# A change to a kernel

A Trainium2 kernel in raw Bass. Each change is traced through the code before it is run; then its result is given, and at the end why.

## The inputs

From the reference program:

~~~python
D_MODEL = 1024
BATCH = 1
SEQ = 512
DEPTH = 1
GRID_W = 64
CTX_LEN = 256
MIX_W = D_MODEL
GDN_W = MIX_W // 2
GDN_DK = 128
GDN_DV = 128
GDN_HEADS = GDN_W // GDN_DV
SSM_W = MIX_W - GDN_W
SSM_HEADDIM = 64
SSM_HEADS = SSM_W // SSM_HEADDIM
SSM_GROUPS = 2
SSM_STATE = 128
SHORT_CONV = 3
CHUNK = 64
D_FF = ((8 * D_MODEL // 3 + 127) // 128) * 128
FFN_CONV = 3
EPS = 1e-6
GDN_SPLITS = (GDN_HEADS * GDN_DK, GDN_HEADS * GDN_DK, GDN_HEADS * GDN_DV, GDN_W, 2 * GDN_HEADS, 2 * GDN_HEADS)
SSM_SPLITS = (SSM_W, SSM_W, SSM_GROUPS * SSM_STATE, SSM_GROUPS * SSM_STATE, 2 * SSM_HEADS)
IN_DIM = sum(GDN_SPLITS) + sum(SSM_SPLITS)
GDN_CONV_CH = 2 * GDN_HEADS * GDN_DK + GDN_HEADS * GDN_DV
SSM_CONV_CH = SSM_W + 2 * SSM_GROUPS * SSM_STATE
DEPTH_2 = 2
Q_BLOCK = 128
N_A = DEPTH_2 // 2
N_B = DEPTH_2 - N_A
ALPHA = (2.0 * DEPTH_2) ** 0.25
BETA = (8.0 * DEPTH_2) ** -0.25
A_HEAD_DIM = 64
A_HEADS = D_MODEL // A_HEAD_DIM
LORA_W = 64
LORA_A = 64
LORA_G = 128
def setup_inputs(seed=0):
    out = dict(first_inputs(seed))
    for name, value in second_inputs(seed + 1).items():
        if name != "x":
            out[name + "_2"] = value
    return out
def setup_inputs(seed=0):
    import zlib
    import numpy as np
    out = dict(_drawn_inputs(seed))
    spreads = {}
    factors = {'ctx': 3.745,
     'c_ctx': 5.155,
     'b_ada': 3.844,
     'norm1_g': 2.746,
     'gdn_norm_g': 6.624,
     'ssm_conv_b': 7.277,
     'ssm_D': 35.432,
     'ssm_norm_g': 4.793,
     'norm2_g': 3.63,
     'ffn_conv_b': 8.0,
     'a_w1_2': 8.0,
     'a_w2_2': 8.0,
     'a_a0_2': 7.003,
     'a_k_k_2': 19.452,
     'a_k_a_2': 5.488,
     'a_lnx_g_2': 5.904,
     'a_lnx_b_2': 8.0,
     'b_subln_g_2': 5.179}
    for name, (base, spread) in spreads.items():
        noise = np.random.default_rng([zlib.crc32(name.encode()), seed]).standard_normal(out[name].shape)
        drawn = base * np.exp(spread * noise) if base else spread * noise
        out[name] = jnp.asarray(drawn.astype(out[name].dtype))
    for name, factor in factors.items():
        out[name] = (out[name] * factor).astype(out[name].dtype)
    return out
~~~

## The kernel

This version passes the check below. Parts that the changes do not touch are left out, as marked.

~~~python
from collections import namedtuple
from contextlib import ExitStack
import numpy as np
import concourse.bass as bass
from concourse import mybir
F32 = mybir.dt.float32
ALU = mybir.AluOpType
ACT = mybir.ActivationFunctionType
AX = mybir.AxisListType
def named(**items):
    return namedtuple("Named", list(items))(**items)
class Program:
# ... lines 13 to 15 left out
P = 128
D = 1024
KD = D // P
SEQ = 512
CTX = 256
TOK = SEQ + CTX
# ... lines 22 to 25 left out
KF = DFF // P
# ... lines 27 to 31 left out
SUBLN_EPS = 1e-5
# ... lines 33 to 35 left out
NEG = -1e30
RING = 3
# ... lines 38 to 88 left out
def build(nc, t, out):
    g = Program(nc, t, out)
    with ExitStack() as ctx:
        def sb(name, n):
            return ctx.enter_context(nc.sbuf_tensor(name, [P, n], F32))
        def sem(name):
            return ctx.enter_context(nc.semaphore(name))
# ... lines 96 to 101 left out
        g.psum = ctx.enter_context(nc.psum_tensor("psum", [P, 4096], F32))
        g.banks = [g.psum[:, 512 * i:512 * (i + 1)] for i in range(8)]
# ... lines 104 to 107 left out
        g.acc_ready = sem("acc_ready")
        g.acc_free = sem("acc_free")
# ... lines 110 to 113 left out
        g.groups = 0
        g.order = weight_order()
        g.release, groups, adas = [], 0, 0
# ... lines 117 to 124 left out
        g.used = 0
        for stage in STAGES:
            stage(g)
def view(g, at, *shape):
    n = int(np.prod(shape))
    v = g.arena[:, at:at + n]
    assert at + n <= 35712, (at, n)
    if len(shape) == 2:
        v = v.rearrange("p (a b) -> p a b", b=shape[1])
    if len(shape) == 3:
        v = v.rearrange("p (a b c) -> p a b c", b=shape[1], c=shape[2])
    return v
def stage_sems(g, ctx, *names):
    g.stage_no += 1
    sems = {n: ctx.enter_context(g.nc.semaphore(f"{n}_{g.stage_no}")) for n in names}
    def clear():
        for x in sems.values():
            g.nc.gpsimd.sem_clear(x)
    ctx.callback(clear)
    return named(**sems)
def stream_weights(g, sp, chunks, ahead=RING):
    end = min(g.used + chunks + ahead, len(g.order))
    for n in range(g.loaded, end):
        if n >= RING:
            sp.wait_ge(*g.release[n - RING])
        name, i = g.order[n]
        src = g.t[name][i]
        sp.dma_start(g.slots[n % RING][:, 0:src.shape[1]], src).then_inc(g.landed[n % RING], 16)
    g.loaded = end
def chunk_at(g, pe, n, kt, cols):
    pe.wait_ge(g.landed[n % RING], 16 * (n // RING + 1))
    return g.slots[n % RING][:, 0:kt * cols].rearrange("p (k m) -> p k m", k=kt)
# ... lines 157 to 161 left out
        for off, rhs, width in parts:
# ... lines 163 to 169 left out
def bcast(ap, axis, shape):
    return ap.unsqueeze(axis).to_broadcast(shape)
# ... lines 172 to 178 left out
        sq = view(g, 12288, 2, TOK)
        inv = view(g, 12288 + 2 * TOK, TOK)
# ... lines 181 to 183 left out
        gain = view(g, 12288 + 3 * TOK + 32, KD, 2)
        small = view(g, SMALL_AT, KD, 32)
# ... lines 186 to 188 left out
            def _(sp):
                sp.dma_start(xc[:, :, :], g.t["xc"]).then_inc(s.inputs, 16)
                sp.dma_start(cv[:, :, :], g.t["cc"]).then_inc(s.inputs, 16)
                sp.dma_start(g.consts[:, :], g.t["consts"]).then_inc(s.inputs, 16)
                sp.dma_start(g.vecs[:, :], g.t["vecs"]).then_inc(s.inputs, 16)
                sp.dma_start(small[:, :, :], g.t["w_small"]).then_inc(s.inputs, 16)
                stream_weights(g, sp, 4)
                sp.wait_ge(s.inputs, 80)
# ... lines 197 to 252 left out
SMALL_AT = 35712 - 256
# ... lines 254 to 257 left out
    bank = g.banks[7]
# ... lines 259 to 266 left out
        mm = pe.transpose(g.banks[6][:, i * P:(i + 1) * P], staged[:, i * P:(i + 1) * P], g.c.ident)
# ... lines 268 to 270 left out
    turned = g.banks[6][:, :].rearrange("p (i j r) -> p i j r", i=4, j=4)[:, :, :, 0:2]
    bias = bcast(g.v.b_ada[:, 16 * part:16 * part + 16].rearrange("p (i j) -> p i j", j=4), 3, [P, 4, 4, 2])
# ... lines 273 to 278 left out
    for name, n, both, at in (("k", 4, 1, 4), ("v", 4, 1, 8), ("q", 4, 0, 0)):
        tiles += [(name, i, both, g.v.gdn_cw, 12, at + i, None) for i in range(n)]
    for name, n, both, at in (("xs", 4, 1, 0), ("B", 2, 1, 4), ("C", 2, 0, 6)):
# ... lines 282 to 290 left out
    small = view(g, SMALL_AT, KD, 32)
# ... lines 292 to 297 left out
        chunk0, group0 = g.used, g.groups
        with nc.Block() as block:
            @block.sync
            def _(sp):
                stream_weights(g, sp, 15, 1)
# ... lines 303 to 404 left out
class Chain:
    def __init__(self, eng, sem):
        self.eng, self.sem, self.n = eng, sem, 0
    def __call__(self, ins):
        ins.then_inc(self.sem, 1)
        self.n += 1
        self.eng.wait_ge(self.sem, self.n)
# ... lines 412 to 416 left out
VISIT = (tuple(range(NC)), tuple(reversed(range(NCX))) + tuple(reversed(range(NCX, NC))))
# ... lines 418 to 440 left out
        s = stage_sems(g, ctx, "sq", "sums", "var", "root", "inv", "spread", "unit", "turned", "copied", "taken", "small_v",
                       "small_a", "gates", "cum", "cum_exp", "tails")
        with nc.Block() as block:
            @block.sync
            def _(sp):
                pass
            @block.tensor
            def _(pe):
                def turn(j):
                    dst, src, c, n = jobs[j]
                    if src is k and c == 0:
                        pe.wait_ge(s.unit, 4)
                    if 3 <= j < 15:
                        pe.wait_ge(s.copied, j - 2)
                    if j >= 15:
                        pe.wait_ge(s.taken, j - 14)
                    for m in range(n):
                        mm = pe.transpose(g.banks[turn_banks[j % 3]][:, m * P:(m + 1) * P], src[:, m, c * P:(c + 1) * P],
                                          g.c.ident)
                    mm.then_inc(s.turned, 1)
# ... lines 461 to 615 left out
    tte, X, kde = view(g, 10240, 8, 64), view(g, 10752, 4, P), view(g, 11264, 2, 4, P)
    r0, r2 = g.slots[0], g.slots[2]
    wt = r0[:, 0:1024].rearrange("p (q b n) -> p q b n", q=2, b=8)
    S = [r0[:, 1024 + 1024 * i:2048 + 1024 * i].rearrange("p (b n) -> p b n", b=8) for i in (0, 1)]
# ... lines 620 to 653 left out
            def _(sp):
                pass
# ... lines 656 to 1142 left out
NORM_AT = 28160
# ... lines 1144 to 1146 left out
    mix, turned = view(g, 4096, 8, SEQ), view(g, 8192, 8, SEQ)
    sq, inv = view(g, 12288, 2, SEQ), view(g, 13312, 5, SEQ)
# ... lines 1149 to 1154 left out
            def _(sp):
                sp.dma_start(x[:, :, :], g.t["xc"][:, :, CTX:TOK]).then_inc(s.x_in, 16)
                stream_weights(g, sp, 0)
                sp.wait_ge(s.x_in, 16)
# ... lines 1159 to 1176 left out
            def _(act):
                for i in range(8):
                    act.wait_ge(s.taken, i + 1)
                    if i >= 2:
                        act.wait_ge(s.sums, i - 1)
                    act.activation(sq[:, i % 2, :], turned[:, i, :], ACT.Square).then_inc(s.sq, 1)
                for j in range(5):
                    act.wait_ge(s.var, j + 1)
                    act.activation(inv[:, j, :], inv[:, j, :], ACT.Sqrt).then_inc(s.root, 1)
# ... lines 1186 to 1216 left out
    total = chunks * per
    chunk0, group0 = g.used, g.groups
    with nc.Block() as block:
        @block.sync
        def _(sp):
            stream_weights(g, sp, chunks)
        @block.tensor
        def _(pe):
            group = group0
            for i in range(chunks):
                group = gemm(g, pe, chunk0 + i, group, kt, cols, [(0, lambda k: src[:, k, :], SEQ)])
        @block.vector
        def _(eng):
            for i in range(total):
                eng.wait_ge(g.acc_ready, group0 + i + 1)
                evict(eng, i, g.banks[2 * ((group0 + i) % 3)]).then_inc(g.acc_free, 1)
            eng.wait_ge(g.acc_free, group0 + total)
# ... lines 1234 to 1242 left out
        mm = pe.matmul(bank[32 * j:32 * j + 32, 0:P], g.c.ones[:, 0:32], rows[:, j * P:(j + 1) * P],
                       start=(k == 0), stop=(k == KD - 1), skip_group_check=True)
# ... lines 1245 to 1247 left out
        mm = pe.matmul(bank[:, j * P:(j + 1) * P], g.c.spread[:, j * P:(j + 1) * P], rows, start=True, stop=True)
    return mm
def feature_norm(g, src_at, dst_at, gain, bias, eps, centre, scale_shift=None):
    nc = g.nc
    src, dst = view(g, src_at, KD, SEQ), view(g, dst_at, KD, SEQ)
    sq, mean, inv = view(g, NORM_AT, 2, SEQ), view(g, NORM_AT + 1024, P), view(g, NORM_AT + 1536, P)
# ... lines 1254 to 1260 left out
            def _(sp):
                stream_weights(g, sp, 0)
# ... lines 1263 to 1329 left out
    chunk0, group0 = g.used, g.groups
# ... lines 1331 to 1340 left out
            def _(sp):
                stream_weights(g, sp, chunks)
            @block.tensor
            def _(pe):
                group = group0
                for i in range(chunks):
                    group = gemm(g, pe, chunk0 + i, group, KD, 512, [(0, lambda k: h[:, k, :], SEQ)])
# ... lines 1348 to 1396 left out
R_AT, K_AT, V_AT = 0, 4096, 8192
# ... lines 1398 to 1400 left out
def stage_rwkv_proj(g):
# ... lines 1402 to 1410 left out
    chunk0, group0 = g.used, g.groups
    mus = (0, 2, 3, 1, 4, 5)
    with ExitStack() as ctx:
        s = stage_sems(g, ctx, "lora_in", "xx", "mixed", "ksq", "kstat", "kroot", "kinv")
        with nc.Block() as block:
            @block.sync
            def _(sp):
                sp.dma_start(lora2, g.t["lora2"]).then_inc(s.lora_in, 16)
                stream_weights(g, sp, 7)
                sp.wait_ge(s.lora_in, 16)
            @block.tensor
            def _(pe):
                group = group0
# ... lines 1424 to 1430 left out
                for j in range(3):
                    pe.wait_ge(s.mixed, KD * (j + 1))
                    for i in (0, 1):
                        group = gemm(g, pe, chunk0 + 2 * j + i, group, KD, 512,
# ... lines 1435 to 1450 left out
            def _(act):
                for i in range(27):
# ... lines 1453 to 1457 left out
                    if i < 24:
                        ins = act.activation(outs[i // 8][:, i % 8, :], bank[:, :], ACT.Copy)
                    elif i == 24:
                        ins = act.activation(wa[0:64, :], bank[0:64, :], ACT.Tanh)
                    elif i == 25:
                        ins = act.activation(wa[64:128, :], bank[64:128, :], ACT.Copy)
                    else:
                        ins = act.activation(sg, bank[:, :], ACT.Sigmoid)
                    ins.then_inc(g.acc_free, 1)
                    if 8 <= i < 16:
# ... lines 1468 to 1470 left out
                        act.activation(ksq[:, (i - 8) % 7, :], outs[1][:, i - 8, :], ACT.Square,
                                       scale=g.v.k_k[:, i - 8:i - 7]).then_inc(s.ksq, 1)
# ... lines 1473 to 1497 left out
def stage_rwkv_mix(g):
# ... lines 1499 to 1516 left out
    psum = g.psum
# ... lines 1518 to 1525 left out
    def two_banks(first, step, lo, width, n):
        both = psum[:, :].rearrange("p (b n) -> p b n", b=8)[:, first:first + step + 1:step, :]
# ... lines 1528 to 1532 left out
    with ExitStack() as ctx:
# ... lines 1534 to 1541 left out
        with nc.Block() as block:
            @block.sync
            def _(sp):
                stream_weights(g, sp, 0)
# ... lines 1546 to 1573 left out
            def _(pe):
# ... lines 1575 to 1617 left out
                def turn(p, j):
                    if j == 0:
                        pe.wait_ge(s.ct, 2 * p + 2)
                    if j >= 2:
                        pe.wait_ge(s.tok, 4 * p + j - 1)
                    src = (bt, ks[:, p, :], vs[:, p, :], at_)[j]
                    for tile in range(4):
                        mm = pe.transpose(g.banks[j % 2][:, tile * P:(tile + 1) * P], src[:, tile * P:(tile + 1) * P],
                                          g.c.ident)
                    mm.then_inc(s.turn, 1)
# ... lines 1628 to 1791 left out
            def _(act):
                def gates(p):
# ... lines 1794 to 1798 left out
                    act.activation(kp1, bt, ACT.Identity, scale=g.v.k_a[:, p:p + 1],
                                   bias=oka[:, p:p + 1]).then_inc(s.kp1, 1)
# ... lines 1801 to 1822 left out
                def copy_turned(p, j):
                    act.wait_ge(s.turn, 4 * p + j + 1)
                    dst = (rb[p % 2][:, :, :, 64:128], rk[p % 2][:, :, :, 64:128], v_tok(p),
                           rhs[p % 2][:, :, :, 64:128])[j]
                    act.activation(dst, g.banks[j % 2][:, :].rearrange("p (t d n) -> p d t n", t=4, d=2),
                                   ACT.Copy).then_inc(s.tok, 1)
# ... lines 1829 to 1839 left out
                def square(p):
                    act.wait_ge(s.cen, p + 1)
                    act.activation(y2, y_of(p).rearrange("p t d n -> p (t d n)"), ACT.Square).then_inc(s.sq, 1)
                def root(p):
                    act.wait_ge(s.var, p + 1)
                    act.activation(yvar, yvar, ACT.Sqrt).then_inc(s.root, 1)
                def affine(p):
                    act.wait_ge(s.turned, p + 1)
                    act.activation(y2, g.banks[2][:, :], ACT.Identity, bias=g.v.lnx_b[:, p:p + 1],
                                   scale=g.v.lnx_g[:, p:p + 1]).then_inc(s.aff, 1)
# ... lines 1850 to 1885 left out
            def _(dve):
# ... lines 1887 to 1891 left out
                def centre(p):
# ... lines 1893 to 1896 left out
                    dve.scalar_tensor_tensor(y, bcast(ysum, 2, [P, 8, 64]), -1.0 / 64, y,
                                             ALU.mult, ALU.add).then_inc(s.cen, 1)
                def variance(p):
                    dve.wait_ge(s.sq, p + 1)
                    dve.tensor_reduce(yvar, y2.rearrange("p (b n) -> p b n", b=8), AX.X, ALU.add).then_inc(s.red2, 1)
                    dve.wait_ge(s.red2, p + 1)
                    dve.tensor_scalar(yvar, yvar, 1.0 / 64, GN_EPS, ALU.mult, ALU.add).then_inc(s.var, 1)
                def unit(p):
                    y = y_of(p).rearrange("p t d n -> p (t d) n")
                    dve.wait_ge(s.root, p + 1)
                    dve.reciprocal(yvar, yvar).then_inc(s.rinv, 1)
                    dve.wait_ge(s.rinv, p + 1)
                    dve.tensor_tensor(y, y, bcast(yvar, 2, [P, 8, 64]), ALU.mult).then_inc(s.hat, 1)
                def add_bonus(p):
                    dve.wait_ge(s.aff, p + 1)
                    dve.tensor_tensor(y2, y2, vs[:, p, :], ALU.add).then_inc(s.plus, 1)
# ... lines 1913 to 1916 left out
                def sums(p):
                    dve.wait_ge(s.sig, 2 * p + 1)
                    dve.tensor_tensor_scan(ls, g.c.scan, sig, 0.0, ALU.mult, ALU.add).then_inc(s.cum, 1)
# ... lines 1920 to 1937 left out
                def scaled(p):
                    dve.wait_ge(s.agkk, p + 1)
                    dve.wait_ge(s.exp, 4 * p + 1)
                    dve.tensor_tensor(at_, at_, ep, ALU.mult).then_inc(s.prep, 1)
                    dve.wait_ge(s.exp, 4 * p + 3)
# ... lines 1943 to 1945 left out
                    dve.wait_ge(s.exp, 4 * p + 4)
# ... lines 1947 to 1960 left out
                def bonus(p):
                    dve.wait_ge(s.bsum, p + 1)
                    dve.wait_ge(s.turn, 4 * p + 3)
# ... lines 1964 to 1976 left out
                def carry(p):
                    dve.wait_ge(s.outs, 4 * p + 4)
                    r = view(g, R_AT + 512 * p, 4, 2, 64).rearrange("p t q n -> p q t n")
                    dve.tensor_tensor(r, r, two_banks(6, 1, 0, 64, P), ALU.add).then_inc(s.pr, 1)
                    dve.tensor_tensor(mi.rearrange("p (t q) n -> p q t n", q=2), two_banks(6, 1, 64, 64, P),
                                      eye64.unsqueeze(1).unsqueeze(1).to_broadcast([P, 2, 4, 64]),
                                      ALU.add).then_inc(s.pr, 1)
# ... lines 1984 to 1990 left out
                def state(p, c):
                    dve.wait_ge(s.step, 12 * p + 2 * c)
                    dve.scalar_tensor_tensor(G[:, c + 1, :], g.banks[6 + c % 2][:, 0:64], fstep[:, p, c:c + 1],
                                             hf[:, c, :], ALU.mult, ALU.add).then_inc(s.state, 1)
                dve.tensor_scalar(oka, g.v.k_a, -1.0, 1.0, ALU.mult, ALU.add).then_inc(s.once, 1)
# ... lines 1996 to 1998 left out
                for it in range(KD + 3):
# ... lines 2000 to 2013 left out
                    if on(d):
                        variance(d)
                    if on(b):
                        level(b, 2)
                    if on(a):
                        bonus_terms(a)
                        scaled(a)
                    if on(d):
                        unit(d)
# ... lines 2023 to 2050 left out
def residual_product(g, chunks, kt, cols, src):
    x = view(g, X_AT, KD, SEQ)
    def evict(dve, m, bank):
        return dve.scalar_tensor_tensor(x[:, m, :], x[:, m, :], ALPHA, bank[:, :], ALU.mult, ALU.add)
# ... lines 2055 to 2059 left out
def mlp(g):
    nc = g.nc
    x, hid, relu = view(g, X_AT, KD, SEQ), view(g, 0, KF2, SEQ), view(g, NORM_AT, 2, SEQ)
    chunk0, group0 = g.used, g.groups
    with ExitStack() as ctx:
        s = stage_sems(g, ctx, "squared")
        with nc.Block() as block:
            @block.sync
            def _(sp):
                stream_weights(g, sp, 8)
            @block.tensor
            def _(pe):
                group = group0
                for i in range(8):
                    group = gemm(g, pe, chunk0 + i, group, KD, 512, [(0, lambda k: x[:, k, :], SEQ)])
            @block.scalar
            def _(act):
                for i in range(KF2):
                    act.wait_ge(g.acc_ready, group0 + i + 1)
                    if i >= 2:
                        act.wait_ge(s.squared, i - 1)
                    act.activation(relu[:, i % 2, :], g.banks[2 * ((group0 + i) % 3)][:, :], ACT.Relu).then_inc(g.acc_free, 1)
            @block.vector
            def _(dve):
                for i in range(KF2):
                    dve.wait_ge(g.acc_free, group0 + i + 1)
                    dve.tensor_tensor(hid[:, i, :], relu[:, i % 2, :], relu[:, i % 2, :], ALU.mult).then_inc(s.squared, 1)
                dve.wait_ge(s.squared, KF2)
    g.used += 8
    g.groups += KF2
    residual_product(g, 8, KF2, P, hid)
def stage_ln0(g):
    layer_norm(g, 0)
def stage_ln1(g):
    layer_norm(g, 1)
def stage_ln2(g):
# ... lines 2096 to 2274 stand in the diff
                l4 = g.v.lam.rearrange("p (a b n) -> p a b n", a=2, b=2)
                chain(dve.tensor_tensor(lprod[:, :, :], l4[:, :, 0, :], l4[:, :, 1, :], ALU.mult))
                dve.tensor_reduce(lam[:, 0:2], lprod[:, :, :], AX.X, ALU.add).then_inc(s.lam, 1)
# ... lines 2278 to 2353 stand in the diff
    x = view(g, X_AT, KD, SEQ)
    with g.nc.Block() as block:
        @block.sync
        def _(sp):
            sp.dma_start(g.out, x[:, :, :]).then_inc(g.stored, 16)
# ... lines 2359 to 2366 stand in the diff
def col(v):
    return np.asarray(v).reshape(-1, P).T
def rows(v):
    v = np.asarray(v).reshape(1, -1)
    return np.broadcast_to(v, (P, v.shape[1]))
def layout(i):
    w_in = i["w_in"][0]
    o = [512 * n for n in range(4)] + [2048, 2056, 2064]
    small_cols = np.r_[2048:2052, 3600:3608, 2052:2056, 3608:3616, 2056:2064]
    q, k, v, zg = (w_in[:, a:a + 512] for a in o[:4])
    zs, xs, bc = w_in[:, 2064:2576], w_in[:, 2576:3088], w_in[:, 3088:3600]
    a_rows = lambda gdn, ssm: np.concatenate([gdn[0], ssm[0], gdn[1], ssm[1]])
    vec = dict(norm1_g=col(i["norm1_g"]), norm2_g=col(i["norm2_g"]), final_g=col(i["final_norm_g"]),
# ... lines 2380 to 2387 left out
               ssm_d=rows(i["ssm_D"]), lam=rows(i["b_lam_2"]))
# ... lines 2389 to 2395 left out
    return dict(
        xc=fm(np.concatenate([i["ctx"][0], i["x"][0]], 0)), cc=np.ascontiguousarray(cc.reshape(KD, P, 2).transpose(1, 0, 2)),
        vecs=np.ascontiguousarray(vecs), consts=const_matrices(), onehot=bucket_onehot(),
# ... lines 2399 to 2408 left out
def kernel(**inputs):
# ... lines 2410 to 2414 left out
    t["bias_line"] = nc.dram_tensor("bias_line", (8, 640), F32, kind="Internal").ap()
# ... lines 2416 to 2419 left out
    return np.ascontiguousarray(y.transpose(2, 1, 0).reshape(1, SEQ, D))
~~~

## The check

Each version is built for the chip and then run in the instruction-level simulator with its race detector on. The run must end, and the outputs must be finite and agree with the reference within bounds. A version can fail by a data race, a semaphore race, a deadlock, NaN or inf, wrong values, a read of memory that it has not written, or a refusal by the build. The simulator fills memory that was never written with NaN and refuses most reads of bytes that still belong to an earlier tile. The race detector takes semaphore waits and drains, with what follows from them, as order. Queue order serves between TensorE's matmuls and transposes, except in the row-tile case below; on another engine it does not order a compute instruction's write after an earlier compute instruction's read, whatever the distance. It also counts as data races, when nothing orders them, two engines on one PSUM bank and 32-partition quadrant, reads included; two matmuls from different row tiles of one tiling mode into one bank and quadrant; and two Pool instructions in which different Q7 cores both read or both write the same 16 partitions, the cores being counted from each operand's start partition. A wait on an engine's compute instruction covers its earlier compute instructions. Most reads of SBUF or PSUM bytes last written under another tensor's name are refused, padding included.

## Change 1, to the kernel above

~~~diff
--- before.py
+++ after.py
@@ -2096,179 +2096,77 @@
     layer_norm(g, 2)
 def stage_ln3(g):
     layer_norm(g, 3)
-Q_AT, BIAS_AT, REV_AT, O_AT = 0, 12288, 16384, 28160
+Q_AT, PROB_AT, REV_AT, O_AT = 0, 12288, 16384, 28160
+LAM_AT = 32256
 NH = 8
 SCALE = 64 ** -0.5
 def stage_qkv(g):
     nc = g.nc
     x = view(g, X_AT, KD, SEQ)
     q, k, v = view(g, Q_AT, KD, SEQ), view(g, K_AT, KD, SEQ), view(g, V_AT, 4, D)
-    chunk0, group0 = g.used, g.groups
-    with nc.Block() as block:
-        @block.sync
-        def _(sp):
-            stream_weights(g, sp, 6)
-        @block.tensor
-        def _(pe):
-            group = group0
-            for i in (0, 1):
-                group = gemm(g, pe, chunk0 + i, group, KD, 512, [(0, lambda k_: x[:, k_, :], SEQ)])
-            for i in (2, 3):
-                w = chunk_at(g, pe, chunk0 + i, KD, 512)
-                for c in range(4):
-                    if group >= 3:
-                        pe.wait_ge(g.acc_free, group - 2)
-                    for k_ in range(KD):
-                        mm = pe.matmul(g.banks[2 * (group % 3)][:, :], x[:, k_, c * P:(c + 1) * P], w[:, k_, :],
-                                       start=(k_ == 0), stop=(k_ == KD - 1))
-                    mm.then_inc(g.acc_ready, 1)
-                    group += 1
-            for i in (4, 5):
-                group = gemm(g, pe, chunk0 + i, group, KD, 512, [(0, lambda k_: x[:, k_, :], SEQ)])
-        @block.scalar
-        def _(act):
-            for i in range(24):
-                act.wait_ge(g.acc_ready, group0 + i + 1)
-                bank = g.banks[2 * ((group0 + i) % 3)]
-                if i < 8:
-                    ins = act.activation(k[:, i, :], bank[:, :], ACT.Copy)
-                elif i < 16:
-                    j, c = (i - 8) // 4, (i - 8) % 4
-                    ins = act.activation(v[:, c, 512 * j:512 * j + 512], bank[:, :], ACT.Copy)
-                else:
-                    ins = act.activation(q[:, i - 16, :], bank[:, :], ACT.Copy, scale=SCALE)
-                ins.then_inc(g.acc_free, 1)
-            act.wait_ge(g.acc_free, group0 + 24)
-    g.used += 6
-    g.groups += 24
-def stage_bias(g):
-    nc = g.nc
-    bias, rev = view(g, BIAS_AT, NH, SEQ), view(g, REV_AT, NH, SEQ)
-    onehot, table = view(g, O_AT, 640), view(g, O_AT + 640, 8)
-    line = view(g, O_AT + 648, 640)
+    rev = view(g, REV_AT, NH, SEQ)
+    onehot, table, line = view(g, O_AT, 640), view(g, O_AT + 640, 8), view(g, O_AT + 648, 640)
+    lam, lprod = view(g, LAM_AT, 4), view(g, LAM_AT + 4, 2, 64)
     rel = g.t["bias_line"]
     windows = bass.AP(tensor=rel.tensor, offset=0, ap=[[1, P], [640, NH], [1, SEQ]])
+    chunk0, group0 = g.used, g.groups
     with ExitStack() as ctx:
-        s = stage_sems(g, ctx, "tables", "line", "line_sb", "line_out", "rev", "flipped", "bias", "masked")
+        s = stage_sems(g, ctx, "tables", "line", "line_sb", "line_out", "rev", "masked", "chain", "lam", "lam_exp")
         with nc.Block() as block:
             @block.sync
             def _(sp):
                 sp.dma_start(onehot[0:32, :], g.t["onehot"]).then_inc(s.tables, 16)
                 sp.dma_start(table[0:32, :], g.t["rel_bias"]).then_inc(s.tables, 16)
-                stream_weights(g, sp, 0)
                 sp.wait_ge(s.line_sb, 2)
                 sp.dma_start(rel, line[0:NH, :]).then_inc(s.line_out, 16)
                 sp.wait_ge(s.line_out, 16)
                 sp.dma_start(rev[:, :, :], windows).then_inc(s.rev, 16)
+                stream_weights(g, sp, 6)
                 sp.wait_ge(s.rev, 16)
             @block.tensor
             def _(pe):
-                pe.wait_ge(s.tables, 32)
-                pe.matmul(g.banks[0][0:NH, :], table[0:32, :], onehot[0:32, 0:512], start=True, stop=True)
-                pe.matmul(g.banks[1][0:NH, 0:128], table[0:32, :], onehot[0:32, 512:640],
-                          start=True, stop=True).then_inc(s.line, 1)
-                pe.wait_ge(s.rev, 16)
-                pe.wait_ge(s.line_sb, 2)
-                for h in range(NH):
-                    if h >= 2:
-                        pe.wait_ge(s.bias, h - 1)
-                    pe.matmul(g.banks[h % 2][:, :], g.c.flip, rev[:, h, :], start=True, stop=True).then_inc(s.flipped, 1)
-            @block.scalar
-            def _(act):
-                act.wait_ge(s.line, 1)
-                act.activation(line[0:NH, 0:512], g.banks[0][0:NH, :], ACT.Copy).then_inc(s.line_sb, 1)
-                act.activation(line[0:NH, 512:640], g.banks[1][0:NH, 0:128], ACT.Copy).then_inc(s.line_sb, 1)
-                for h in range(NH):
-                    act.wait_ge(s.flipped, h + 1)
-                    act.activation(bias[:, h, :], g.banks[h % 2][:, :], ACT.Copy).then_inc(s.bias, 1)
-            @block.vector
-            def _(dve):
-                dve.wait_ge(s.bias, NH)
-                dve.memset(bias[0:64, :, 448:512], NEG).then_inc(s.masked, 1)
-                dve.wait_ge(s.masked, 1)
-def stage_attention(g):
-    nc = g.nc
-    q, k, v = view(g, Q_AT, KD, SEQ), view(g, K_AT, KD, SEQ), view(g, V_AT, 4, D)
-    bias, o = view(g, BIAS_AT, NH, SEQ), view(g, O_AT, NH, SEQ)
-    prob = [view(g, REV_AT + 1024 * b, 2, SEQ) for b in (0, 1)]
-    turned = [view(g, REV_AT + 2048 + 512 * b, 4, P) for b in (0, 1)]
-    small = view(g, REV_AT + 3072, 2, 8)
-    lam = view(g, REV_AT + 3088, 4)
-    lprod = view(g, REV_AT + 3092, 2, 64)
-    units = [(h, i) for h in range(NH) for i in range(4)]
-    n = len(units)
-    with ExitStack() as ctx:
-        s = stage_sems(g, ctx, "chain", "lam", "lam_exp", "scores", "scored", "max", "exp", "attn", "turned", "copied",
-                       "heads", "out")
-        with nc.Block() as block:
-            @block.sync
-            def _(sp):
-                stream_weights(g, sp, 0)
-            @block.tensor
-            def _(pe):
-                def scores(u):
-                    h, i = units[u]
-                    if u >= 2:
-                        pe.wait_ge(s.scored, 2 * (u - 1))
-                    for m in (0, 1):
-                        half = slice(64 * m, 64 * m + 64)
-                        mm = pe.matmul(g.banks[2 * (u % 2) + m][:, 0:(i + 1) * P], q[half, h, i * P:(i + 1) * P],
-                                       k[half, h, 0:(i + 1) * P], start=True, stop=True)
-                    mm.then_inc(s.scores, 1)
-                def turn(u):
-                    h, i = units[u]
-                    pe.wait_ge(s.attn, u + 1)
-                    if u >= 2:
-                        pe.wait_ge(s.copied, u - 1)
-                    for j in range(i + 1):
-                        mm = pe.transpose(g.banks[4 + u % 2][:, j * P:(j + 1) * P],
-                                          prob[u % 2][:, 0, j * P:(j + 1) * P], g.c.ident)
-                    mm.then_inc(s.turned, 1)
-                def values(u):
-                    h, i = units[u]
-                    pe.wait_ge(s.copied, u + 1)
-                    if i == 0 and h >= 2:
-                        pe.wait_ge(s.out, h - 1)
-                    for j in range(i + 1):
-                        mm = pe.matmul(g.banks[6 + h % 2][:, i * P:(i + 1) * P], v[:, j, h * P:(h + 1) * P],
-                                       turned[u % 2][:, j, :], start=(j == 0), stop=(j == i))
-                    mm.then_inc(s.heads, 1)
-                for u in range(n + 2):
-                    if u < n:
-                        scores(u)
-                    if 1 <= u <= n:
-                        turn(u - 1)
-                    if u >= 2:
-                        values(u - 2)
+                def bias_line():
+                    pe.wait_ge(s.tables, 32)
+                    pe.matmul(g.banks[6][0:NH, :], table[0:32, :], onehot[0:32, 0:512], start=True, stop=True)
+                    pe.matmul(g.banks[7][0:NH, 0:128], table[0:32, :], onehot[0:32, 512:640],
+                              start=True, stop=True).then_inc(s.line, 1)
+                group = group0
+                for i in (0, 1):
+                    group = gemm(g, pe, chunk0 + i, group, KD, 512, [(0, lambda k_: x[:, k_, :], SEQ)])
+                    if i == 0:
+                        bias_line()
+                for i in (2, 3):
+                    w = chunk_at(g, pe, chunk0 + i, KD, 512)
+                    for c in range(4):
+                        if group >= 3:
+                            pe.wait_ge(g.acc_free, group - 2)
+                        for k_ in range(KD):
+                            mm = pe.matmul(g.banks[2 * (group % 3)][:, :], x[:, k_, c * P:(c + 1) * P], w[:, k_, :],
+                                           start=(k_ == 0), stop=(k_ == KD - 1))
+                        mm.then_inc(g.acc_ready, 1)
+                        group += 1
+                for i in (4, 5):
+                    group = gemm(g, pe, chunk0 + i, group, KD, 512, [(0, lambda k_: x[:, k_, :], SEQ)])
             @block.scalar
             def _(act):
                 act.wait_ge(s.lam, 1)
                 act.activation(lam[:, 0:2], lam[:, 0:2], ACT.Exp).then_inc(s.lam_exp, 1)
-                def copy_out(u):
-                    h, i = units[u]
-                    act.wait_ge(s.turned, u + 1)
-                    if u >= 2:
-                        act.wait_ge(s.heads, u - 1)
-                    act.activation(turned[u % 2][:, 0:i + 1, :],
-                                   g.banks[4 + u % 2][:, 0:(i + 1) * P].rearrange("p (j n) -> p j n", n=P),
-                                   ACT.Copy).then_inc(s.copied, 1)
-                def head_out(h):
-                    act.wait_ge(s.heads, 4 * (h + 1))
-                    act.activation(o[:, h, :], g.banks[6 + h % 2][:, :], ACT.Copy).then_inc(s.out, 1)
-                for u in range(n + 1):
-                    if u < n:
-                        h, i = units[u]
-                        act.wait_ge(s.max, u + 1)
-                        for m in (0, 1):
-                            act.activation(prob[u % 2][:, m, 0:(i + 1) * P], prob[u % 2][:, m, 0:(i + 1) * P], ACT.Exp,
-                                           bias=small[:, u % 2, m:m + 1],
-                                           accum_out=small[:, u % 2, 2 + m:3 + m]).then_inc(s.exp, 1)
-                    if u >= 3 and (u - 3) % 4 == 3:
-                        head_out((u - 3) // 4)
-                    if u >= 1:
-                        copy_out(u - 1)
-                head_out(NH - 1)
-                act.wait_ge(s.out, NH)
+                for i in range(24):
+                    if i == 4:
+                        act.wait_ge(s.line, 1)
+                        act.activation(line[0:NH, 0:512], g.banks[6][0:NH, :], ACT.Copy).then_inc(s.line_sb, 1)
+                        act.activation(line[0:NH, 512:640], g.banks[7][0:NH, 0:128], ACT.Copy).then_inc(s.line_sb, 1)
+                    act.wait_ge(g.acc_ready, group0 + i + 1)
+                    bank = g.banks[2 * ((group0 + i) % 3)]
+                    if i < 8:
+                        ins = act.activation(k[:, i, :], bank[:, :], ACT.Copy)
+                    elif i < 16:
+                        j, c = (i - 8) // 4, (i - 8) % 4
+                        ins = act.activation(v[:, c, 512 * j:512 * j + 512], bank[:, :], ACT.Copy)
+                    else:
+                        ins = act.activation(q[:, i - 16, :], bank[:, :], ACT.Copy, scale=SCALE)
+                    ins.then_inc(g.acc_free, 1)
+                act.wait_ge(g.acc_free, group0 + 24)
             @block.vector
             def _(dve):
                 chain = Chain(dve, s.chain)
@@ -2278,76 +2176,196 @@
                 dve.wait_ge(s.lam_exp, 1)
                 chain(dve.tensor_tensor(lam[:, 2:3], lam[:, 1:2], lam[:, 0:1], ALU.subtract))
                 chain(dve.tensor_scalar(lam[:, 3:4], lam[:, 2:3], -LAMBDA_INIT, None, ALU.add))
-                def front(u):
-                    h, i = units[u]
-                    width = (i + 1) * P
-                    dve.wait_ge(s.scores, u + 1)
-                    if u >= 2:
-                        dve.wait_ge(s.turned, u - 1)
-                    for m in (0, 1):
-                        dve.tensor_tensor(prob[u % 2][:, m, 0:width], g.banks[2 * (u % 2) + m][:, 0:width],
-                                          bias[:, h, SEQ - width:SEQ], ALU.add).then_inc(s.scored, 1)
-                    dve.wait_ge(s.scored, 2 * (u + 1))
-                    chain(dve.tensor_reduce(small[:, u % 2, 0:2], prob[u % 2][:, :, 0:width], AX.X, ALU.max))
-                    dve.tensor_scalar(small[:, u % 2, 0:2], small[:, u % 2, 0:2], -1.0, None, ALU.mult).then_inc(s.max, 1)
-                def back(u):
-                    h, i = units[u]
-                    width = (i + 1) * P
-                    b = u % 2
-                    dve.wait_ge(s.exp, 2 * (u + 1))
-                    chain(dve.reciprocal(small[:, b, 4:6], small[:, b, 2:4]))
-                    chain(dve.tensor_scalar(small[:, b, 6:7], small[:, b, 5:6], lam[:, 3:4], None, ALU.mult))
-                    chain(dve.tensor_scalar(prob[b][:, 1, 0:width], prob[b][:, 1, 0:width], small[:, b, 6:7], None,
-                                            ALU.mult))
-                    dve.scalar_tensor_tensor(prob[b][:, 0, 0:width], prob[b][:, 0, 0:width], small[:, b, 4:5],
-                                             prob[b][:, 1, 0:width], ALU.mult, ALU.add).then_inc(s.attn, 1)
-                for u in range(n + 1):
-                    if u < n:
-                        front(u)
-                    if u >= 1:
-                        back(u - 1)
-def stage_subln(g):
+                dve.wait_ge(s.rev, 16)
+                dve.memset(rev[64:128, :, 448:512], NEG).then_inc(s.masked, 1)
+                dve.wait_ge(s.masked, 1)
+    g.used += 6
+    g.groups += 24
+def stage_attention(g):
     nc = g.nc
-    o, out = view(g, O_AT, NH, SEQ), view(g, Q_AT, KD, SEQ)
-    sq, inv = view(g, REV_AT, 2, SEQ), view(g, REV_AT + 1024, 2, SEQ)
-    gain = view(g, REV_AT + 2048, 1)
+    q, k, v = view(g, Q_AT, KD, SEQ), view(g, K_AT, KD, SEQ), view(g, V_AT, 4, D)
+    rev, o, out = view(g, REV_AT, NH, SEQ), view(g, O_AT, NH, 4, P), view(g, Q_AT, KD, SEQ)
+    prob = [view(g, PROB_AT + 1024 * b, 2, SEQ) for b in range(3)]
+    turned = [view(g, PROB_AT + 3072 + 512 * b, 4, P) for b in (0, 1)]
+    junk = view(g, REV_AT + 4096, P)
+    lam, gain = view(g, LAM_AT + 3, 1), view(g, LAM_AT + 4, 1)
+    units = [(h, i) for h in range(NH) for i in range(4)]
+    n = len(units)
+    top = view(g, LAM_AT + 8, n, 2)
+    sum0, sum1, ratio, coef, power, var = (view(g, LAM_AT + 8 + 2 * n + n * j, n) for j in range(6))
+    turns, early = {}, 23
+    for it in range(n + 2):
+        if it >= 2:
+            turns["unit", it - 2] = len(turns)
+        if early <= it < early + 4:
+            turns["head", it - early] = len(turns)
+    for h in range(4, NH):
+        turns["head", h] = len(turns)
     with ExitStack() as ctx:
-        s = stage_sems(g, ctx, "gain", "sq", "sums", "var", "root", "inv", "out")
+        s = stage_sems(g, ctx, "gain", "chain", "scores", "top", "max", "exp", "attn", "turned", "copied", "values", "sq",
+                       "oev", "var", "root", "rinv", "scaled")
         with nc.Block() as block:
             @block.sync
             def _(sp):
                 stream_weights(g, sp, 0)
             @block.tensor
             def _(pe):
-                for h in range(NH):
-                    pe.wait_ge(s.sq, h + 1)
-                    if h >= 2:
-                        pe.wait_ge(s.var, h - 1)
-                    pe.matmul(g.banks[h % 2][:, :], g.c.ones, sq[:, h % 2, :], start=True, stop=True).then_inc(s.sums, 1)
+                def scores(u):
+                    h, i = units[u]
+                    width = (i + 1) * P
+                    banks = [g.banks[2 * (u % 2) + m][:, 0:width] for m in (0, 1)]
+                    if u >= 2:
+                        pe.wait_ge(s.exp, 2 * (u - 1))
+                    for m in (0, 1):
+                        pe.matmul(banks[m], g.c.flip, rev[:, h, SEQ - width:SEQ], start=True, stop=False)
+                    for m in (0, 1):
+                        half = slice(64 * m, 64 * m + 64)
+                        pe.matmul(banks[m], q[half, h, i * P:(i + 1) * P], k[half, h, 0:width],
+                                  start=False, stop=True).then_inc(s.scores, 1)
+                def turn(u):
+                    h, i = units[u]
+                    t = turns["unit", u]
+                    pe.wait_ge(s.attn, u + 1)
+                    if t >= 2:
+                        pe.wait_ge(s.copied, t - 1)
+                    for j in range(i + 1):
+                        mm = pe.transpose(g.banks[4 + t % 2][:, j * P:(j + 1) * P],
+                                          prob[u % 3][:, 0, j * P:(j + 1) * P], g.c.ident)
+                    mm.then_inc(s.turned, 1)
+                def values(u):
+                    h, i = units[u]
+                    pe.wait_ge(s.copied, turns["unit", u] + 1)
+                    if i == 0 and h >= 2:
+                        pe.wait_ge(s.oev, h - 1)
+                        pe.wait_ge(s.sq, 4 * (h - 1))
+                    for j in range(i + 1):
+                        mm = pe.matmul(g.banks[6 + h % 2][:, i * P:(i + 1) * P], turned[u % 2][:, j, :],
+                                       v[:, j, h * P:(h + 1) * P], start=(j == 0), stop=(j == i))
+                    mm.then_inc(s.values, 1)
+                def turn_head(h):
+                    t = turns["head", h]
+                    pe.wait_ge(s.scaled, h + 1)
+                    pe.wait_ge(s.copied, t - 1)
+                    for i in range(4):
+                        mm = pe.transpose(g.banks[4 + t % 2][:, i * P:(i + 1) * P], o[:, h, i, :], g.c.ident)
+                    mm.then_inc(s.turned, 1)
+                for it in range(n + 3):
+                    if it < n:
+                        scores(it)
+                    if 2 <= it < n + 2:
+                        turn(it - 2)
+                    if early <= it < early + 4:
+                        turn_head(it - early)
+                    if it >= 3:
+                        values(it - 3)
+                for h in range(4, NH):
+                    turn_head(h)
             @block.scalar
             def _(act):
-                for h in range(NH):
-                    if h >= 2:
-                        act.wait_ge(s.sums, h - 1)
-                    act.activation(sq[:, h % 2, :], o[:, h, :], ACT.Square).then_inc(s.sq, 1)
-                    act.wait_ge(s.var, h + 1)
-                    act.activation(inv[:, h % 2, :], inv[:, h % 2, :], ACT.Sqrt).then_inc(s.root, 1)
+                def exponentials(u):
+                    h, i = units[u]
+                    width = (i + 1) * P
+                    act.wait_ge(s.max, u + 1)
+                    if u >= 3:
+                        act.wait_ge(s.turned, turns["unit", u - 3] + 1)
+                    for m, total in ((0, sum0), (1, sum1)):
+                        act.activation(prob[u % 3][:, m, 0:width], g.banks[2 * (u % 2) + m][:, 0:width], ACT.Exp,
+                                       bias=top[:, u, m:m + 1], accum_out=total[:, u:u + 1]).then_inc(s.exp, 1)
+                def copy_turned(u):
+                    h, i = units[u]
+                    t = turns["unit", u]
+                    act.wait_ge(s.turned, t + 1)
+                    if u >= 2:
+                        act.wait_ge(s.values, u - 1)
+                    act.activation(turned[u % 2][:, 0:i + 1, :],
+                                   g.banks[4 + t % 2][:, 0:(i + 1) * P].rearrange("p (j n) -> p j n", n=P),
+                                   ACT.Copy).then_inc(s.copied, 1)
+                def square(u):
+                    h, i = units[u]
+                    act.wait_ge(s.values, u + 1)
+                    if u >= 1:
+                        act.wait_ge(s.sq, u)
+                    act.activation(junk, g.banks[6 + h % 2][:, i * P:(i + 1) * P], ACT.Square,
+                                   accum_out=power[:, u:u + 1]).then_inc(s.sq, 1)
+                def root(half):
+                    act.wait_ge(s.var, half + 1)
+                    part = var[:, 16 * half:16 * half + 16]
+                    act.activation(part, part, ACT.Sqrt).then_inc(s.root, 1)
+                def head_out(h):
+                    t = turns["head", h]
+                    act.wait_ge(s.turned, t + 1)
+                    act.activation(out[:, h, :], g.banks[4 + t % 2][:, :], ACT.Copy, scale=gain).then_inc(s.copied, 1)
+                act.wait_ge(s.gain, 1)
+                for it in range(n + 3):
+                    if 2 <= it < n + 2:
+                        copy_turned(it - 2)
+                    if early <= it < early + 4:
+                        head_out(it - early)
+                    if it < n:
+                        exponentials(it)
+                    if it >= 3:
+                        square(it - 3)
+                    if it == 20:
+                        root(0)
+                root(1)
+                for h in range(4, NH):
+                    head_out(h)
+                act.wait_ge(s.copied, len(turns))
             @block.vector
             def _(dve):
+                chain = Chain(dve, s.chain)
                 dve.tensor_scalar(gain, g.v.subln, 1.0 - LAMBDA_INIT, None, ALU.mult).then_inc(s.gain, 1)
-                dve.wait_ge(s.gain, 1)
-                for h in range(NH):
-                    dve.wait_ge(s.sums, h + 1)
-                    if h >= 2:
-                        dve.wait_ge(s.out, h - 1)
-                    dve.tensor_scalar(inv[:, h % 2, :], g.banks[h % 2][:, :], 1.0 / P, SUBLN_EPS,
-                                      ALU.mult, ALU.add).then_inc(s.var, 1)
-                    dve.wait_ge(s.root, h + 1)
-                    dve.reciprocal(inv[:, h % 2, :], inv[:, h % 2, :]).then_inc(s.inv, 1)
-                    dve.wait_ge(s.inv, h + 1)
-                    dve.scalar_tensor_tensor(out[:, h, :], o[:, h, :], gain, inv[:, h % 2, :],
-                                             ALU.mult, ALU.mult).then_inc(s.out, 1)
-                dve.wait_ge(s.out, NH)
+                def maxima(u):
+                    h, i = units[u]
+                    both = g.psum[:, 1024 * (u % 2):1024 * (u % 2) + 1024].rearrange("p (m n) -> p m n", m=2)
+                    dve.wait_ge(s.scores, 2 * (u + 1))
+                    dve.tensor_reduce(top[:, u, :], both[:, :, 0:(i + 1) * P], AX.X, ALU.max).then_inc(s.top, 1)
+                    dve.wait_ge(s.top, u + 1)
+                    dve.tensor_scalar(top[:, u, :], top[:, u, :], -1.0, None, ALU.mult).then_inc(s.max, 1)
+                def difference(u):
+                    h, i = units[u]
+                    width = (i + 1) * P
+                    dve.wait_ge(s.exp, 2 * (u + 1))
+                    chain(dve.reciprocal(ratio[:, u:u + 1], sum1[:, u:u + 1]))
+                    chain(dve.scalar_tensor_tensor(coef[:, u:u + 1], ratio[:, u:u + 1], lam, sum0[:, u:u + 1],
+                                                   ALU.mult, ALU.mult))
+                    p0, p1 = prob[u % 3][:, 0, 0:width], prob[u % 3][:, 1, 0:width]
+                    dve.scalar_tensor_tensor(p0, p1, coef[:, u:u + 1], p0, ALU.mult, ALU.add).then_inc(s.attn, 1)
+                def head_in(h):
+                    dve.wait_ge(s.values, 4 * (h + 1))
+                    dve.tensor_copy(o[:, h, :, :], g.banks[6 + h % 2][:, :].rearrange("p (i e) -> p i e", i=4)).then_inc(s.oev, 1)
+                def variance(half):
+                    part = slice(16 * half, 16 * half + 16)
+                    dve.wait_ge(s.sq, 16 * (half + 1))
+                    chain(dve.scalar_tensor_tensor(var[:, part], sum0[:, part], SUBLN_EPS, sum0[:, part], ALU.mult, ALU.mult))
+                    dve.scalar_tensor_tensor(var[:, part], power[:, part], 1.0 / P, var[:, part],
+                                             ALU.mult, ALU.add).then_inc(s.var, 1)
+                def inverse(half):
+                    part = slice(16 * half, 16 * half + 16)
+                    dve.wait_ge(s.root, half + 1)
+                    dve.reciprocal(var[:, part], var[:, part]).then_inc(s.rinv, 1)
+                def scale(h):
+                    dve.wait_ge(s.rinv, h // 4 + 1)
+                    dve.wait_ge(s.oev, h + 1)
+                    dve.tensor_tensor(o[:, h, :, :], o[:, h, :, :], bcast(var[:, 4 * h:4 * h + 4], 2, [P, 4, P]),
+                                      ALU.mult).then_inc(s.scaled, 1)
+                for it in range(n + 4):
+                    if it < n:
+                        maxima(it)
+                    if 1 <= it <= n:
+                        difference(it - 1)
+                    if it >= 7 and it % 4 == 3:
+                        head_in((it - 7) // 4)
+                    if it == 20:
+                        variance(0)
+                    if it == 21:
+                        inverse(0)
+                    if 21 <= it < 25:
+                        scale(it - 21)
+                variance(1)
+                inverse(1)
+                for h in range(4, NH):
+                    scale(h)
 def stage_attention_out(g):
     residual_product(g, 2, KD, 512, view(g, Q_AT, KD, SEQ))
 def stage_store(g):
@@ -2359,8 +2377,8 @@
             sp.wait_ge(g.stored, 16)
 STAGES = [stage_norm1, stage_in_proj, stage_heads, stage_mixers, stage_mix, stage_out_proj, stage_norm2,
           stage_ffn_up, stage_ffn_down, stage_final_norm, stage_rwkv_proj, stage_rwkv_mix, stage_rwkv_out,
-          stage_ln0, mlp, stage_ln1, stage_qkv, stage_bias, stage_attention,
-          stage_subln, stage_attention_out, stage_ln2, mlp, stage_ln3, stage_store]
+          stage_ln0, mlp, stage_ln1, stage_qkv, stage_attention,
+          stage_attention_out, stage_ln2, mlp, stage_ln3, stage_store]
 def tiled(w, cols):
     k, n = w.shape
     return np.ascontiguousarray(w.reshape(k // P, P, n // cols, cols).transpose(2, 1, 0, 3).reshape(n // cols, P, -1))
~~~

### Trace

1. Hunks in order.
 - Constants: `BIAS_AT` becomes `PROB_AT` (12288); `LAM_AT = 32256` is new.
 - `stage_qkv` absorbs `stage_bias`: the tables, `line`, `rev`, banks 6 and 7 for the bias line, and the mask moved onto `rev[64:128, :, 448:512]`; it also takes the lambda chain from `stage_attention`.
 - `stage_attention`: the bias enters through a flip matmul into the score banks 0 to 3. There are three `prob` buffers, turns on banks 4 and 5, and values on banks 6 and 7 in token layout. ACT squares and DVE evicts those two banks. The subln work is folded in, with `top`, `sum0` to `var`, `junk`, and a `turns` table.
 - `STAGES` loses `stage_bias` and `stage_subln`.

2. Can `stage_qkv` deadlock, since SP waits `s.line_sb` before `stream_weights(g, sp, 6)`? The preceding stage streams with `ahead=RING`, so three chunks are already requested. PE needs only chunk 0 for groups 0 to 3; group 3 may need an earlier `acc_free`, which ACT supplies at i=0. Then `bias_line()` runs after `tables` reaches 32. ACT evicts i=0..3, and at i=4 waits `s.line`, which arrives. `line_sb` reaches 2, SP stores the line, waits 16, loads `rev`, then streams. ACT's first wait, `s.lam`, is met by DVE without PE. No cycle is present.

3. Bias-line banks: gemm uses 0, 2 and 4 through `2 * (group % 3)`, while the line uses 6 and 7. ACT reads them after `s.line`. They are disjoint from gemm.

4. Is the mask on the right half? The flip matmul sends partition p to 127-p, so `rev[64:128]` becomes rows 0..63, as the old `bias[0:64]` had. A zero times -1e30 is 0, so nothing becomes NaN. DVE waits `s.rev` 16 before the memset and waits `masked` after it. The values are right.

5. Arena: `prob` covers 12288..15360 and `turned` 15360..16384, where `rev` begins. `o` covers 28160..32256. The statistics start at 32264: 64 columns for `top`, then 192, ending at 32520. `lam` at `LAM_AT + 3` was written in `stage_qkv`; `gain` overwrites the dead `lprod`. `junk` is 20480..20608; `X_AT` stands in lines left out, so overlap with `x` cannot be decided here.

6. Algebra: `coef` = lam·sum0/sum1, so p0 holds sum0 times the attention. `var` = power/128 + eps·sum0², and its root divides out sum0 exactly. The gain is applied per feature after the transpose. The result agrees with the old formula.

7. Scores: for u=2, `pe.wait_ge(s.exp, 2)` means that both exps of unit 0 have read banks 0 and 1. The flip matmuls start each bank; the halves accumulate with `start=False`, each half into its own bank. `maxima` waits `2 * (u + 1)` and precedes the exp through `s.max`. These banks are ordered.

8. Turns: units 0..20 take t=0..20, it=23 gives unit 21 t=21 and head 0 t=22, unit 31 gets t=35, and head 7 gets t=39. PE and ACT issue the same sequence. `pe.wait_ge(s.copied, t - 1)` covers the copy of t-2 on the same bank. `exponentials(3)` waits `turned` for unit 0 before reusing `prob[0]`. These counts close.

9. Banks 6 and 7: PE writes in `values(u)`, ACT reads in `square(u)`, and DVE reads in `head_in(h)`. Is ACT's read of one quarter ordered against PE's write of the next quarter of the same bank? All four units of a head use `g.banks[6 + h % 2]`.
 - ACT it=3: `copy_turned(1)`, `exponentials(3)`, then `square(0)`, which waits `s.values` 1 and reads bank 6, columns 0:128.
 - PE it=4: `scores(4)` waits exp 6, which ends at `exponentials(2)`. `turn(2)` waits attn 3 and copied 1; attn 3 comes from `difference(2)`, again after exp 6. `values(1)` waits copied 2, from `copy_turned(1)`.
 - Every one of those ACT instructions precedes `square(0)`. DVE's own route to attn 3 also carries `maxima(3)`, which depends only on `scores(3)`, and that waits exp 4.
 So `values(1)` writes bank 6, columns 128:256, with nothing ordering it after `square(0)`. The `s.sq` wait exists only for `i == 0 and h >= 2`, so it does not apply.

10. Do the disjoint columns excuse it? The Trainium skill's PSUM page says that two engines on one bank × quadrant collide at any address, with TensorE writes against ScalarE reads among the measured pairs. Both accesses span all 128 partitions. This is a bank conflict.

11. A middle trip: `square(5)` is issued at ACT it=8, and `values(6)` at PE it=9 waits copied 7, from `copy_turned(6)` at the head of ACT it=8, before `square(5)`. The same gap recurs.

12. `head_in(0)` at DVE it=7 waits `values` 4. `square(3)` at ACT it=6 also waits `values` 4 and comes after `exponentials(6)`. The latest ACT event DVE has seen is exp 14, from `exponentials(6)`. Both read bank 6 unordered, and reads against reads count too. This is a second conflict of the same class.

13. Loop progress: `values(8)` waits oev 1 and sq 4, from DVE it=7 and ACT it=6, both before PE it=11 in dependence. `root(0)` at ACT it=20 follows `square(17)`, and `variance(0)` needs sq 16, from `square(15)` at ACT it=18. The tail is `variance(1)`, `root(1)`, `inverse(1)`, `scale`, `turn_head`, `head_out`. No deadlock is seen.

14. Weighing: `stage_qkv` looks sound, and the attention arithmetic and counts are right. The unresolved `junk` address would come no earlier than the first square, while the bank 6 conflict between `square(0)` and `values(1)` is missing an order on every schedule. The forecast is a data race on PSUM bank 6, with `head_in` against `square` behind it.

Verdict before the run: it fails with a data race (chance of passing: 4 in 100).

### Result

The version failed with a data race.

~~~text
PsumBankConflict: PSUM bank conflict (core 0): PE WRITE(psum) and the earlier Activation READ(psum) both use PSUM bank 6, partitions 0-31, and nothing orders them: the earlier instruction is Activation instruction #677 and engine PE is only synchronized with Activation instructions through #674.
Prior Instruction I-14369 : ACT Activation wait:S[values_15]>=1 out=[dt.float32@arena_set+20480:[[35712, 128], [1, 128]], dt.float32@arena_set+32456:[[35712, 128], [1, 1]]] in=[dt.float32@psum_set+3072:[[4096, 128], [1, 128]], 0, 1, 0] func=ActivationFunctionType.Square  update:S[sq_15]++1
Current Instruction I-13912 :  PE Matmult wait:S[copied_15]>=2 out=[dt.float32@psum_set+3200:[[4096, 128], [1, 128]]] in=[dt.float32@arena_set+8192:[[35712, 128], [1, 128]], dt.float32@arena_set+15872:[[35712, 128], [1, 128]]] start_tensor_calc=True stop_tensor_calc=False tile_size=(128, 128) tile_position=(0, 0) 
~~~

## Trying a fix

Step 9 found it: `square(0)`, Activation #677, reads bank 6 while `values(1)` writes columns 128:256 with only `copied` 2 behind it, PE being synchronized through #674. Each value write needs the preceding square of its head; step 12's `head_in` needs all four.

~~~diff
--- before.py
+++ after.py
@@ -2239,4 +2239,6 @@
                         pe.wait_ge(s.oev, h - 1)
                         pe.wait_ge(s.sq, 4 * (h - 1))
+                    if i >= 1:
+                        pe.wait_ge(s.sq, u)
                     for j in range(i + 1):
                         mm = pe.matmul(g.banks[6 + h % 2][:, i * P:(i + 1) * P], turned[u % 2][:, j, :],
@@ -2334,4 +2336,5 @@
                 def head_in(h):
                     dve.wait_ge(s.values, 4 * (h + 1))
+                    dve.wait_ge(s.sq, 4 * (h + 1))
                     dve.tensor_copy(o[:, h, :, :], g.banks[6 + h % 2][:, :].rearrange("p (i e) -> p i e", i=4)).then_inc(s.oev, 1)
                 def variance(half):
~~~

`values(u)` now follows `square(u - 1)`, issued one ACT trip earlier, and `head_in(h)` follows the last square of its head, issued at ACT trip 4h+6 against DVE trip 4h+7. Neither wait closes a cycle, and the last one asks 32 of 32 squares. The return to a bank keeps its `oev` and `sq` waits. The remaining risk is a hidden fault, chiefly `junk` at 20480, should `x` lie there; a pass is likely. Chance of passing: 84 in 100.

The patched version passed the check.

The run confirms that no conflict, deadlock or wrong value is left in the check; the patched version was not run on a chip. The patch cures the fault. It gives up overlap of a square with the next value write of its head, and with `head_in`. The `head_in` line was not tested alone. "`values(u)` now follows `square(u - 1)`" holds only under `if i >= 1`. Untried: `square(it - 3)` ahead of `copy_turned(it - 2)`.

## Why change 1 failed

The rule, from the message and the Trainium skill's PSUM page, goes by bank and quadrant, not by address, and counts reads against reads.

In `stage_attention` of the kernel before the change, only `head_out` read banks 6 and 7, after `s.heads` reached `4 * (h + 1)`, and `s.out` held their reuse.

A chip would be exposed too: the page measures TensorE writes against ScalarE reads, disjoint columns included, as error 1004 when the two streams overlap in time, with mostly wrong data for the reader. This kernel was not run there.

The trace in hindsight. Step 9 decided it, and step 10 supplied the rule; both hold.

Recounted: `scores(4)` waits 2·3 = 6; head 7 has t=39; the statistics end at 32264 + 64 + 192 = 32520.

Step 12's second conflict, `head_in(0)` against `square(3)`, holds by the code, but no run shows it. The patched version orders that pair too.

Step 5 left `junk` against `X_AT` open because of left-out lines. The patched version still writes `junk` at 20480 and passes, so that write did not spoil the checked outputs. It also leaves the mask of step 4 and the algebra of step 6 alone, and keeps the waits that step 13 gives for `values(8)`.

To carry over. When a change lets a second engine read parts of a PSUM bank while a matmul loop still fills other columns of it, check that each read is ordered, by a wait or by what follows from other waits, before the next write of the same bank and quadrant in every trip, not only where the bank changes owner. Where two engines read the same bank and quadrant, order their reads as well.
